# A change to a kernel

A Trainium2 kernel in raw Bass. Each change is traced through the code before it is run; then its result is given, and at the end why.

## The inputs

From the reference program:

~~~python
D_MODEL = 1024
BATCH = 1
SEQ = 512
DEPTH = 2
N_META = 16
BLOCK = 128
N_FRONT = BLOCK - N_META
ROPE_THETA = 500000.0
ROT_FRAC_DIV = 4
EPS = 1e-6
NEG_INF = -1e30
D_FF = 2816
DIFF_HEADS = 4
DIFF_HEAD_DIM = 64
DIFF_V_DIM = 2 * DIFF_HEAD_DIM
DIFF_EPS = 1e-5
MLA_HEADS = 4
MLA_NOPE = 128
MLA_ROPE = 64
MLA_V = 128
MLA_Q_RANK = 256
MLA_KV_RANK = 256
SWA_HEADS = 16
SWA_KV_HEADS = 2
SWA_GROUP = SWA_HEADS // SWA_KV_HEADS
SWA_HEAD_DIM = 64
WINDOW = 128
N_EVEN = (DEPTH + 1) // 2
N_ODD = DEPTH // 2
DIFF_QK_COLS = DIFF_HEADS * 2 * DIFF_HEAD_DIM
DIFF_V_COLS = DIFF_HEADS * DIFF_V_DIM
AB_SPLITS = (DIFF_QK_COLS,
             2 * DIFF_QK_COLS,
             2 * DIFF_QK_COLS + DIFF_V_COLS,
             2 * DIFF_QK_COLS + DIFF_V_COLS + MLA_Q_RANK,
             2 * DIFF_QK_COLS + DIFF_V_COLS + MLA_Q_RANK + MLA_KV_RANK)
AB_IN_COLS = AB_SPLITS[-1] + MLA_ROPE
AB_OUT_COLS = DIFF_V_COLS + MLA_HEADS * MLA_V
SWA_Q_COLS = SWA_HEADS * SWA_HEAD_DIM
~~~

The reference program's inputs, by name, type and shape:

~~~text
x: float32 [1, 512, 1024]
meta_tokens: float32 [16, 1024]
ffn1_norm: float32 [2, 1024]
ffn1_w_gate: float32 [2, 1024, 2816]
ffn1_w_up: float32 [2, 1024, 2816]
ffn1_w_down: float32 [2, 2816, 1024]
mix_norm: float32 [2, 1024]
ab_w_in: float32 [1, 1024, 2112]
diff_lambda_q1: float32 [1, 64]
diff_lambda_k1: float32 [1, 64]
diff_lambda_q2: float32 [1, 64]
diff_lambda_k2: float32 [1, 64]
diff_subln: float32 [1, 128]
mla_q_norm: float32 [1, 256]
mla_w_uq: float32 [1, 256, 768]
mla_kv_norm: float32 [1, 256]
mla_w_ukv: float32 [1, 256, 1024]
ab_w_out: float32 [1, 1024, 1024]
swa_w_qkv: float32 [1, 1024, 1280]
swa_b_qkv: float32 [1, 1280]
swa_sinks: float32 [1, 16]
swa_w_out: float32 [1, 1024, 1024]
swa_b_out: float32 [1, 1024]
ffn2_norm: float32 [2, 1024]
ffn2_w_gate: float32 [2, 1024, 2816]
ffn2_w_up: float32 [2, 1024, 2816]
ffn2_w_down: float32 [2, 2816, 1024]
final_norm: float32 [1024]
~~~

## The kernel

This version passes the check below. Parts that the changes do not touch are left out, as marked.

~~~python
from contextlib import ExitStack
import numpy as np
import concourse.bass as bass
from concourse import mybir
F32 = mybir.dt.float32
F32R = mybir.dt.float32r
BF16 = mybir.dt.bfloat16
ACT = mybir.ActivationFunctionType
ALU = mybir.AluOpType
AX = mybir.AxisListType
P = 128
D = 1024
KD = D // P
META = 16
SEQ = 512
T = META + SEQ
HALF_T = T // 2
F = 2816
FH = F // P // 2
# ... lines 20 to 25 left out
SH, SD = 16, 64
KT_MAX = FH
ZEROED = {"ab": 8, "late": 12, "swa": 16}
TILE_START = [0] + [META + P * i for i in range(4)]
# ... lines 30 to 35 left out
N_ROW = 4 * 64 + SH
# ... lines 37 to 45 left out
    def ps(self, pair):
        return pair[:, 0:len(self.chunks), 0:self.width]
    def sb(self, row):
        return row[:, self.first:T].rearrange("p (c n) -> p c n", c=len(self.chunks))
    def ps_at(self, pair, token, n):
        bank = (token - self.first) // self.width
        col = (token - self.first) % self.width
        return pair[:, bank, col:col + n]
ALL = Span(0)
OUT = Span(META)
class Tile:
    def __init__(self, kind, dst, index=0, k=KD, src="x", bias=None):
        self.kind, self.dst, self.index = kind, dst, index
        self.k, self.src, self.bias = k, src, bias
        self.jobs = []
        self.beats = None
class Item:
    def __init__(self, kind, i, hd, g, p):
        self.kind, self.i, self.hd, self.g, self.p = kind, i, hd, g, p
# ... lines 65 to 73 left out
        self.width = META + P * i if i else P
        self.chunks = ([(0, 0, self.width)] if self.width <= 512 else
                       [(c, c * HALF_T, HALF_T) for c in range(2)])
def ab_units():
    units = [[Tile("low_rank", "craw", i)] for i in range(4)]
    units += [[Tile("rope_m", "kr")]]
    uq = [Tile("plain", "mqn", i, 2, "cq") for i in range(4)]
    uq += [Tile("rope_m", "mqr", i, 2, "cq") for i in range(2)]
    ukv = [Tile("plain", "mkn", i, 2, "ckv") for i in range(4)]
    ukv += [Tile("value", "mv", i, 2, "ckv") for i in range(4)]
    units += [uq[0:3], uq[3:6], ukv[0:4], ukv[4:8]]
# ... lines 85 to 97 stand in the diff
    if which == "ab":
        for kind, g0 in (("mla", 0), ("diff", 5)):
            items += [Item(kind, i, hd, g0 + hd, i - 1) for hd in range(4) for i in range(1, 5)]
            items += [Item(kind, 0, hd, g0 + 4, hd) for hd in range(4)]
# ... lines 102 to 104 left out
def beats_of(items):
    beats = [{} for _ in range(len(items) + 6)]
    for it in items:
# ... lines 108 to 119 left out
        for step, beat in steps.items():
            assert step not in beats[beat]
            beats[beat][step] = it
    while not beats[-1]:
        beats.pop()
# ... lines 125 to 131 stand in the diff
        for k, n in zip(ks, tiles_each):
            at["o"] += n
            unit_k.append(k)
            unit_last.append(at["o"] - 1)
        stages.append(st)
# ... lines 137 to 144 left out
        st.update(last=True, norm=at["norm"], sq0=at["sq"])
        at["sq"] += KD
    def ffn(n, span):
        at["gated"] = 2 * FH * (n + 1)
        for half in range(2):
            first = half == 0
            units("gu", [KD] * 2 * FH, [1] * 2 * FH, w0=(2 * n + half) * 2 * FH, f0=(2 * n + half) * FH,
                  norm=at["norm"], span=span, stats=stats(span, at["sq"]) if first else None)
            st = units("dn", [FH] * KD, [1] * KD, k=FH, span=span, scale=0.5, weights="dn",
                       w0=(2 * n + half) * KD, act_lo=(2 * n + half + 1) * FH, last=False)
        splits_h(st)
    def projections(which, its_units):
        st = units("proj", [sum(t.k for t in ts) for ts in its_units], [len(ts) for ts in its_units],
                   which=which, units=its_units, norm=at["norm"], act_lo=at["gated"], stats=stats(ALL, at["sq"]))
        flat = [t for ts in its_units for t in ts]
# ... lines 160 to 164 left out
        for n, t in enumerate(flat):
# ... lines 166 to 170 left out
            if t.kind == "low_rank":
                at["sq"] += 1
                at["low"] += 1
                t.sq, t.low = at["sq"], at["low"]
                if t.index % 2:
                    t.jobs.append(("columns", at["a"], at["sq"]))
                    at["a"] += 1
# ... lines 178 to 185 stand in the diff
        tiles = {(t.dst, t.index): t for t in flat}
        items = attention_items(which)
        in_pair = [None, None]
        for m, it in enumerate(items):
# ... lines 190 to 208 left out
                it.after = None, tiles["dk", it.hd], tiles["dv", it.hd]
            elif it.kind == "swa" and it.i == 1:
                it.after = None, tiles["sq", it.hd], tiles["sv", 0]
            it.before = [items[m - k] if m >= k else None for k in range(5)]
        att["g"] = items[-1].g + 1
        st.update(flat=flat, items=items, beats=beats_of(items), groups=att["g"])
    def out_projection(weights, span, bias):
        st = units("dn", [KD] * KD, [1] * KD, k=KD, span=span, scale=1.0, bias=bias,
                   weights=weights, w0=0, act_lo=None, o_lo=att["g"])
        splits_h(st)
    def overlap(early, shared):
        proj, dn = stages[-2:]
# ... lines 221 to 237 left out
    stages.append(dict(kind="final", stats=stats(OUT, at["sq"])))
    return stages, unit_k, unit_last
def build(nc, x_t, w_gu, w_dn, w_ab, w_uq, w_ukv, w_abo, w_swa, w_swo, params, row, consts,
          tables, masks, out):
    stages, unit_k, unit_last = plan()
    ab, swa = (st for st in stages if st["kind"] == "proj")
    stats_of_ab = ab["stats"]["r"]
    ctx = ExitStack()
    with ctx:
        cursor = [(nc.sbuf_base + 31) // 32 * 32]
        def place(name, shape, dt, at=None):
            n = int(np.prod(shape[1:])) * (2 if dt == BF16 else 4)
            offset = cursor[0] if at is None else at
            if at is None:
                cursor[0] = (offset + n + 31) // 32 * 32
            return nc.alloc_sbuf_tensor_at(name, shape, dt, offset=offset)
        ROW = T * 4
# ... lines 255 to 260 left out
        act_lo = place("act_lo", [P, FH, T], F32R)
        raw = place("raw", [P, 2, KT_MAX * P], F32)
        w_hi = place("w_hi", [P, 2, KT_MAX * P], F32R)
        w_lo = place("w_lo", [P, 2, KT_MAX * P], F32R)
        at_square = cursor[0]
        square = place("square", [P, T], F32)
# ... lines 267 to 280 stand in the diff
        row_sum = place("row_sum", [P, 2, 8], F32)
        inv_sum = place("inv_sum", [P, 2, 8], F32)
        coef = place("coef", [P, 2], F32)
        sink_s = place("sink_s", [P, 8], F32)
        sink_e = place("sink_e", [P, 8], F32)
        neg_sink = place("neg_sink", [P, 16], F32)
# ... lines 287 to 294 stand in the diff
        pt_ab = place("pt_ab", [P, 2, 5 * P], F32, cursor[0] - 2 * ROW)
        cursor[0] += 2 * 5 * P * 4 - 2 * ROW
        cos_p, sin_p, cos_m, sin_m = (tab[:, i, :] for i in range(4))
        at_att = cursor[0]
# ... lines 299 to 305 left out
        kr = [(att[3], att[8])]
        first_squares = att[4:12]
        dq = att[0:3] + att[15:16]
        dk = [(att[i], att[i + 1]) for i in (4, 6, 9, 11)]
        dv = place("dv", [P, 5, 512], F32, at_att + 19 * ROW)
        mv = place("mv", [P, 5, 512], F32, at_att + 19 * ROW + 10240)
        sq = place("sq", [P, 8, T], F32, at_att)
        sq = [sq[:, i, :] for i in range(8)]
        sk = [place("sk", [P, T], F32, at_att + 8 * ROW)]
# ... lines 315 to 317 left out
        sk_win = place("sk_win", [P, 2, 4, 2 * P + META], F32, at_att + 9 * ROW + 29 * P * 4)
        dest = {"dq": dq, "dk": dk, "kr": kr, "mqn": mqn, "mqr": mqr, "mkn": mkn, "dv": dv,
                "mv": mv, "sq": sq, "sk": sk, "sv": sv}
        craw = place("craw", [P, 4, T], F32, at_act + 4 * ROW)
        pre = place("pre", [P, T], F32, at_act + 8 * ROW)
        turned = place("turned", [P, T], F32, at_act + 9 * ROW)
# ... lines 324 to 333 left out
        tiles_ps = [ctx.enter_context(nc.psum_tensor(f"tile{i}", [P, 2, 512], F32)) for i in range(2)]
        aux_ps = [ctx.enter_context(nc.psum_tensor(f"aux{i}", [P, 2, 512], F32)) for i in range(2)]
# ... lines 336 to 340 left out
        def sem(name):
            return ctx.enter_context(nc.semaphore(name))
        consts_in, tables_in, params_in = sem("consts_in"), sem("tables_in"), sem("params_in")
        h_in = [sem(f"h_in{i}") for i in range(4)]
        landed = [sem("landed0"), sem("landed1")]
        hi_ready = sem("hi_ready")
        lo_ready = sem("lo_ready")
        tile_full = sem("tile_full")
        tile_out = sem("tile_out")
        aux_full = sem("aux_full")
        aux_out = sem("aux_out")
# ... lines 352 to 360 left out
        act_lo_ready = sem("act_lo_ready")
        lam_ready = sem("lam_ready")
        lam_exp = sem("lam_exp")
# ... lines 364 to 369 stand in the diff
        exp_done = sem("exp_done")
        mix_ready = sem("mix_ready")
        pt_full = sem("pt_full")
# ... lines 373 to 384 left out
        zeroed = sem("zeroed")
# ... lines 386 to 391 left out
        def _(sp):
            sp.dma_start(raw[:, 0, 0:KD * P], w_gu[0, :, :]).then_inc(landed[0], 16)
            sp.dma_start(par[:, :], params).then_inc(params_in, 16)
            for part in range(4):
                ks = slice(part * KD // 4, (part + 1) * KD // 4)
                sp.dma_start(h[:, ks, :], x_t[:, ks, :]).then_inc(h_in[part], 16)
# ... lines 398 to 404 stand in the diff
                with sp.Fori(first, last) as i:
                    for c in range(2):
                        sp.wait_ge(lo_ready, i * 2 + (u0 + c - 1))
# ... lines 408 to 429 stand in the diff
            sp.wait_ge(stored, 16 * KD)
        @block.tensor
        def _(pe):
            def product(pair, span, blk, slot, x_hi, x_lo, start, stop):
                wh = w_hi[:, slot, blk * P:(blk + 1) * P]
                wl = w_lo[:, slot, blk * P:(blk + 1) * P]
                for n, (w, x) in enumerate(((wh, x_hi), (wh, x_lo), (wl, x_hi))):
                    for bank, t0 in span.chunks:
                        mm = pe.matmul(pair[:, bank, 0:span.width], w, x[:, t0:t0 + span.width],
                                       start=start and n == 0, stop=stop and n == 2)
                return mm
            def stats_columns(a, span, sq_done):
                pe.wait_ge(summed, sq_done)
                if a >= 2:
                    pe.wait_ge(aux_out, a - 1)
                for j, t0 in enumerate(span.stat_starts):
                    mm = pe.matmul(aux_ps[a % 2][:, 0, j:j + 1], square_sum[:, t0:t0 + P], one_col,
                                   start=True, stop=True)
                mm.then_inc(aux_full, 1)
            def stats_spread(a, span, r):
                pe.wait_ge(rstd_ready, r + 1)
                if a >= 2:
                    pe.wait_ge(aux_out, a - 1)
                for j, t0 in enumerate(span.stat_starts):
                    mm = pe.matmul(span.ps_at(aux_ps[a % 2], t0, P),
                                   rstd[:, j:j + 1].to_broadcast([P, P]), ident, start=True, stop=True)
                mm.then_inc(aux_full, 1)
            def gate_up(st):
                u0, o0, span, norm, s = st["u0"], st["o0"], st["span"], st["norm"], st["stats"]
                first = 0
                if s:
                    for c in range(2):
                        pe.wait_ge(lo_ready, u0 + c + 1)
                        if o0 + c >= 2:
                            pe.wait_ge(tile_out, o0 + c - 1)
                        for k in range(KD):
                            if c == 0:
                                pe.wait_ge(xg_lo_ready, KD * norm + k + 1)
                            mm = product(tiles_ps[(o0 + c) % 2], span, k, (u0 + c) % 2,
                                         xg_hi[:, k, :], xg_lo[:, k, :], k == 0, k == KD - 1)
                            if c == 1 and k == KD // 2:
                                stats_spread(s["a"] + 1, span, s["r"])
# ... lines 472 to 478 stand in the diff
                    for c in range(2):
                        pe.wait_ge(lo_ready, f * 2 + (u0 + c + 1))
                        pe.wait_ge(tile_out, f * 2 + (o0 + c - 1))
                        for k in range(KD):
                            mm = product(tiles_ps[(o0 + c) % 2], span, k, (u0 + c) % 2,
                                         xg_hi[:, k, :], xg_lo[:, k, :], k == 0, k == KD - 1)
                        mm.then_inc(tile_full, 1)
            def down(st):
                u0, o0, span, nk = st["u0"], st["o0"], st["span"], st["k"]
                if st["act_lo"]:
                    pe.wait_ge(act_lo_ready, st["act_lo"] - 1)
                else:
                    pe.wait_ge(o_lo, st["o_lo"])
                    rest = [k for k in range(nk) if k not in st["early"]]
                    for c in range(2):
                        for k in rest:
                            mm = product(tiles_ps[(o0 + c) % 2], span, k, (u0 + c) % 2,
                                         act_hi[:, k, :], act_lo[:, k, :], False, k == rest[-1])
                        mm.then_inc(tile_full, 1)
                with pe.Fori(0 if st["act_lo"] else 1, KD // 2) as i:
                    for c in range(2):
                        pe.wait_ge(lo_ready, i * 2 + (u0 + c + 1))
                        pe.wait_ge(tile_out, i * 2 + (o0 + c - 1))
                        for k in range(nk):
                            if k == nk - 1 and c == 0 and st["act_lo"]:
                                pe.wait_ge(act_lo_ready, st["act_lo"])
                            mm = product(tiles_ps[(o0 + c) % 2], span, k, (u0 + c) % 2,
                                         act_hi[:, k, :], act_lo[:, k, :], k == 0, k == nk - 1)
                        mm.then_inc(tile_full, 1)
            def early_blocks(proj, blocks):
                st = proj["out"]
                for c, k in blocks:
                    if k == st["early"][0]:
                        pe.wait_ge(lo_ready, st["u0"] + c + 1)
# ... lines 513 to 519 stand in the diff
                            act_hi[:, k, :], act_lo[:, k, :], k == st["early"][0], False)
            def auxiliary(jobs, pair=None):
                for what, a, of in jobs:
                    if what == "columns":
                        stats_columns(a, ALL, of)
                    elif what == "spread":
                        stats_spread(a, ALL, of)
                    else:
                        if of.bias is None:
                            pe.wait_ge(tile_out, of.o + 1)
                        else:
                            pe.wait_ge(biased, of.biased)
# ... lines 532 to 540 stand in the diff
                                pe.transpose(to[:, 0, (j - 1) * P:j * P],
                                             pre[:, TILE_START[j]:TILE_START[j] + P], ident)
                            mm = pe.transpose(to[:, 1, 0:P], pre[:, 0:P], ident)
                        mm.then_inc(aux_full, 1)
            def scores(it):
                q0 = TILE_START[it.i]
                if it.after:
                    plain, rope, value = it.after
                    if plain:
                        pe.wait_ge(tile_out, plain.o + 1)
                        pe.wait_ge(aux_out, plain.jobs[0][1] + 1)
                    pe.wait_ge(rope_done, rope.rope)
                    pe.wait_ge(aux_out, value.jobs[0][1] + 1)
                for c, (x, pair, before) in enumerate(it.sets):
# ... lines 555 to 557 left out
                    if it.kind == "swa":
                        lo = 0 if it.i > 1 else P
# ... lines 560 to 618 left out
            def turn_output(it):
# ... lines 620 to 626 left out
                mm.then_inc(o_turned, 1)
# ... lines 628 to 643 left out
            def projections(st):
                s, beats = st["stats"], iter(st["beats"])
                n = 0
                for at, its_tiles in enumerate(st["units"]):
                    u = st["u0"] + at
                    pe.wait_ge(lo_ready, u + 1)
                    blk = 0
                    for t in its_tiles:
                        if t.beats is None:
                            pe.wait_ge(tile_out, t.o - 1)
# ... lines 654 to 660 stand in the diff
                            src_hi, src_lo, k0 = xg_hi, xg_lo, 0
                        else:
                            src_hi, src_lo, k0 = act_hi, act_lo, 0 if t.src == "cq" else 2
                            pe.wait_ge(low_lo_ready, k0 + 2)
                        for k in range(t.k):
                            if n == 0:
                                pe.wait_ge(xg_lo_ready, KD * st["norm"] + k + 1)
                            mm = product(pair, ALL, blk, u % 2, src_hi[:, k0 + k, :],
# ... lines 669 to 677 left out
                        mm.then_inc(tile_full, 1)
# ... lines 679 to 818 left out
                for at, its_tiles in enumerate(st["units"]):
# ... lines 820 to 846 left out
        def _(dve):
            steps = [0]
            def step(ins):
                steps[0] += 1
                ins.then_inc(vec_step, 1)
                dve.wait_ge(vec_step, steps[0])
# ... lines 853 to 856 left out
            def residual_lo(norm, d, span):
                dve.wait_ge(xg_hi_ready, d + (norm * KD + 1))
                cols = slice(span.first, T)
                dve.scalar_tensor_tensor(
# ... lines 861 to 864 left out
                    op0=ALU.mult, op1=ALU.subtract).then_inc(xg_lo_ready, 1)
            def residual_square(sq0, d, span):
                row = h[:, bass.ds(d, 1), span.first:T].rearrange("p a n -> p (a n)")
                dve.wait_ge(summed, d + sq0)
                dve.tensor_tensor(square[:, span.first:T], row, row, ALU.mult).then_inc(squared, 1)
            def stats_mean(a, span, n_features):
                dve.wait_ge(aux_full, a + 1)
                n = len(span.stat_starts)
                dve.tensor_scalar(mean_sq[:, 0:n], aux_ps[a % 2][:, 0, 0:n], 1.0 / n_features, EPS,
                                  ALU.mult, ALU.add).then_inc(aux_out, 1)
            def stats_take(a, span, dst):
                dve.wait_ge(aux_full, a + 1)
                dve.tensor_copy(span.sb(dst[:, :]), span.ps(aux_ps[a % 2])).then_inc(aux_out, 1)
                dve.wait_ge(aux_out, a + 1)
            split_lo(0, KD)
            dve.wait_ge(params_in, 16)
            for d in range(KD):
                dve.wait_ge(h_in[d // 2], 16)
                residual_lo(0, d, ALL)
                if d:
                    dve.wait_ge(squared, d + 1)
                    so_far = first_squares[0] if d == 1 else square_sum
                    if d > 1:
                        dve.wait_ge(summed, d - 1)
# ... lines 889 to 898 stand in the diff
            ins.then_inc(lam_ready, 1)
            dve.wait_ge(lam_exp, 1)
            step(dve.tensor_tensor(lam[:, 4:5], lam[:, 3:4], lam[:, 2:3], ALU.subtract))
# ... lines 902 to 908 stand in the diff
                if s:
                    stats_mean(s["a"], span, D)
                    stats_take(s["a"] + 1, span, rbc)
                def feature(f, i, ks):
                    pair = [tiles_ps[(o0 + c) % 2] for c in range(2)]
                    dve.wait_ge(tile_full, i * 2 + (o0 + 1))
                    dve.tensor_tensor(span.sb(g_buf[:, :]), span.ps(pair[0]), span.sb(rbc[:, :]), ALU.mult
                                      ).then_inc(tile_out, 1)
                    split_lo(u0 + 2, ks[0], i)
                    dve.wait_ge(tile_full, i * 2 + (o0 + 2))
                    dve.tensor_tensor(span.sb(u_buf[:, :]), span.ps(pair[1]), span.sb(rbc[:, :]), ALU.mult
                                      ).then_inc(tile_out, 1)
                    dve.wait_ge(silu_ready, i + (f0 + 1))
                    dve.wait_ge(tile_out, i * 2 + (o0 + 2))
# ... lines 923 to 933 left out
            def down(st):
                u0, o0, span = st["u0"], st["o0"], st["span"]
                def pair(i, ks):
                    for c in range(2):
                        d = i * 2 + c
                        row = span.sb(h[:, bass.ds(d, 1), :].rearrange("p a n -> p (a n)"))
                        ps = span.ps(tiles_ps[(o0 + c) % 2])
                        dve.wait_ge(tile_full, i * 2 + (o0 + c + 1))
                        if st["weights"] == "dn":
                            ins = dve.scalar_tensor_tensor(out=row, in0=ps, scalar=0.5, in1=row,
                                                           op0=ALU.mult, op1=ALU.add)
                        elif st["bias"]:
                            ins = dve.scalar_tensor_tensor(out=row, in0=ps, scalar=par[:, bass.ds(d + C_BOUT, 1)],
                                                           in1=row, op0=ALU.add, op1=ALU.add)
                        else:
                            ins = dve.tensor_tensor(row, ps, row, ALU.add)
                        ins.then_inc(tile_out, 1)
                        if st["last"]:
                            dve.wait_ge(tile_out, i * 2 + (o0 + c + 1))
# ... lines 953 to 955 left out
                        if st["last"] and st["norm"] < NORMS - 1:
                            residual_lo(st["norm"], d, span)
                if st["act_lo"] is None:
                    dve.wait_ge(lo_ready, u0 + 2)
# ... lines 960 to 965 stand in the diff
                    if what == "columns":
                        stats_mean(a, ALL, 256)
# ... lines 968 to 1003 stand in the diff
                        cols = slice(of.index * P, (of.index + 1) * P)
                        dve.wait_ge(aux_full, a + 1)
                        dve.tensor_copy(dst[0:META, 0, cols], src[0:META, 1, 0:P])
                        dve.tensor_copy(dst[:, 1:5, cols],
                                        src[:, 0, :].rearrange("p (j n) -> p j n", j=4)
                                        ).then_inc(aux_out, 1)
            def maxima(it):
                for c, (x, pair, _) in enumerate(it.sets):
                    slot = scores_ps[pair]
                    dve.wait_ge(scores_full, x + 1)
                    if it.kind == "swa":
                        lo = 0 if it.i > 1 else P
# ... lines 1016 to 1018 left out
                        dve.scalar_tensor_tensor(out=neg_max[:, it.g % 2, k], in0=row_max[:, it.g % 2, k],
                                                 scalar=-it.scale,
                                                 in1=neg_sink[:, 2 * it.hd:2 * it.hd + 2],
                                                 op0=ALU.mult, op1=ALU.min).then_inc(max_ready, 1)
                    else:
                        k = 2 * it.p + c
                        src, axis = ((slot[:, 0, 0:it.width], AX.X) if len(it.chunks) == 1 else
                                     (slot[:, :, 0:HALF_T], AX.XY))
                        step(dve.tensor_reduce(row_max[:, it.g % 2, k:k + 1], src, axis, ALU.max))
                        dve.tensor_scalar(neg_max[:, it.g % 2, k:k + 1], row_max[:, it.g % 2, k:k + 1],
# ... lines 1029 to 1035 stand in the diff
            def combine(it):
                k = 2 * it.p
                dve.wait_ge(exp_done, it.sets[1][0] + 1)
                step(dve.reciprocal(coef[:, 0:1], row_sum[:, it.g % 2, k + 1:k + 2]))
                step(dve.scalar_tensor_tensor(out=coef[:, 1:2], in0=row_sum[:, it.g % 2, k:k + 1],
# ... lines 1041 to 1045 left out
                dve.scalar_tensor_tensor(out=mix[:, it.m % 2, 0:w], in0=e_diff[it.m % 2][1][:, 0:w],
                                         scalar=coef[:, 1:2], in1=e_diff[it.m % 2][0][:, 0:w],
                                         op0=ALU.mult, op1=ALU.add).then_inc(mix_ready, 1)
            def normalise(it):
                sums = row_sum[:, it.g % 2, :]
                if it.kind == "swa":
                    dve.wait_ge(sink_exp, it.hd + 1)
# ... lines 1053 to 1097 left out
            def projections(st):
# ... lines 1099 to 1102 left out
                for at, its_tiles in enumerate(st["units"]):
                    u = st["u0"] + at
                    for t in its_tiles:
# ... lines 1106 to 1109 left out
                        if t.kind in ("rope_p", "rope_m", "value"):
                            dst = pre
                        else:
                            dst = dest[t.dst][t.index]
                        r = rbcs[t.src]
                        if dst is pre and turned_last:
                            dve.wait_ge(rope_done, turned_last)
                        dve.tensor_tensor(ALL.sb(dst[:, :]), ALL.ps(pair), ALL.sb(r[:, :]), ALU.mult
                                          ).then_inc(tile_out, 1)
                        if t.bias is not None:
                            col = C_BQKV + t.bias
                            dve.wait_ge(tile_out, t.o + 1)
                            dve.tensor_scalar(pre[:, :], pre[:, :], par[:, col:col + 1], None, ALU.add
                                              ).then_inc(biased, 1)
                            dve.wait_ge(biased, t.biased)
                        if t.beats and t.beats[1][0]:
                            beat(next(beats))
                        if t is its_tiles[-1] and t.beats is None:
                            split_lo(u + 2, unit_k[u + 2])
                        if t.kind == "low_rank":
                            col = (C_QN, C_QN + 1, C_KVN, C_KVN + 1)[t.index]
                            dve.wait_ge(low_hi_ready, t.low)
                            dve.scalar_tensor_tensor(out=act_lo[:, t.index, :], in0=craw[:, t.index, :],
# ... lines 1133 to 1138 stand in the diff
                            beat(next(beats))
                for steps in beats:
                    beat(steps)
            dve.wait_ge(tables_in, 16)
            for st in stages:
# ... lines 1144 to 1149 left out
                else:
# ... lines 1151 to 1153 left out
                    for d in range(KD):
                        col = (NORMS - 1) * KD + d
                        dve.scalar_tensor_tensor(out=final[:, d, META:T], in0=h[:, d, META:T],
                                                 scalar=par[:, col:col + 1], in1=rbc[:, META:T],
                                                 op0=ALU.mult, op1=ALU.mult).then_inc(final_ready, 1)
        @block.gpsimd
        def _(pool):
# ... lines 1161 to 1177 left out
            def zeros(*rows):
                for row in rows:
                    zero_steps[0] += 1
                    pool.memset(row, 0.0).then_inc(zeroed, 1)
                    pool.wait_ge(zeroed, zero_steps[0])
# ... lines 1183 to 1200 left out
            def projections(st, taken):
                beats = iter(st["beats"])
                for at, its_tiles in enumerate(st["units"]):
                    u = st["u0"] + at
                    for t in its_tiles:
# ... lines 1206 to 1210 left out
                        if t.beats:
                            for _ in t.beats[0]:
                                beat(next(beats))
                            split_lo(u + 2, unit_k[u + 2])
                            for there in t.beats[1]:
                                if there:
                                    beat(next(beats))
# ... lines 1218 to 1224 stand in the diff
                if s:
                    rstd_of(s["a"], s["r"], len(s["span"].stat_starts))
                    taken = s["a"] + 1
                if st["kind"] == "proj":
                    pool.wait_ge(act_lo_ready, st["act_lo"])
# ... lines 1230 to 1234 left out
                if st["kind"] == "dn" and st["last"]:
                    if not st["act_lo"]:
                        pool.wait_ge(o_lo, st["o_lo"])
                    sum_squares(st["sq0"], KD, st["span"], taken)
                elif st["kind"] == "proj":
                    taken = projections(st, taken)
# ... lines 1241 to 1254 stand in the diff
        inv = np.power(f(500000.0), -np.arange(0, width, 2, dtype=f) / f(width)).astype(f)
        ang = pos[:, None] * inv[None, :]
        cos, sin = np.cos(ang).astype(f), np.sin(ang).astype(f)
        for p in range(P):
# ... lines 1259 to 1265 stand in the diff
    masks = np.concatenate([np.eye(P), np.where(k > q, 0.0, MASKED), np.where(k <= q, 0.0, MASKED)],
                           axis=1).astype(mybir.dt.np(BF16))
    return con, tab, masks
def kernel(**inputs):
# ... lines 1270 to 1272 left out
    def units(w):
# ... lines 1274 to 1287 left out
    w_ab = np.concatenate([cut[3], cut[4], cut[5], cut[5]] + by_head, axis=1)
# ... lines 1289 to 1307 left out
    row = np.concatenate([x["diff_lambda_q1"][0], x["diff_lambda_k1"][0], x["diff_lambda_q2"][0],
                          x["diff_lambda_k2"][0], x["swa_sinks"][0].reshape(2, 8).T.reshape(-1)])
    tokens = np.concatenate([x["meta_tokens"], x["x"][0]], axis=0)
    con, tab, masks = shape_constants()
# ... lines 1312 to 1327 left out
~~~

## The check

Each version is built for the chip and then run in the instruction-level simulator with its race detector on. The run must end, and the outputs must be finite and agree with the reference within bounds. A version can fail by a data race, a semaphore race, a deadlock, NaN or inf, wrong values, a read of memory that it has not written, or a refusal by the build. The simulator fills memory that was never written with NaN and refuses most reads of bytes that still belong to an earlier tile.

## Change 1, to the kernel above

~~~diff
--- before.py
+++ after.py
@@ -85,13 +85,16 @@
     for i in range(4):
         units += [[Tile("rope_p", "dq", i)], [Tile("rope_p", "dk", i)], [Tile("value", "dv", i)]]
     for n, unit in enumerate(units[9:]):
-        unit[0].beats = [(), (True, True)] if n == 0 else [(4,), (True, True)] if n < 9 else [(), (True, True)]
+        if unit[0].kind == "value":
+            unit[0].beats = [(4,) if n < 9 else (), (True, True)]
+        else:
+            unit[0].beats = [(3, 6) if 0 < n < 9 else (4,), (True, False)]
     return units
 def swa_units():
     units = [[Tile("rope_p", "sk", bias=0)], [Tile("value", "sv", bias=1)]]
     units += [[Tile("rope_p", "sq", i, bias=2 + i)] for i in range(8)]
     for n, unit in enumerate(units[2:]):
-        unit[0].beats = [(), (False, False)] if n == 0 else [(2, 5), (True, True)]
+        unit[0].beats = [(), (False, False)] if n == 0 else [(2, 4, 6), (True, False)]
     return units
 def attention_items(which):
     items = []
@@ -125,7 +128,7 @@
     return beats
 def plan():
     unit_k, unit_last, stages = [], [], []
-    at = dict(o=0, a=0, r=0, sq=KD, norm=0, rope=0, bias=0, low=0)
+    at = dict(o=0, a=0, r=0, sq=KD, norm=0, rope=0, bias=0, low=0, swap=0)
     att = dict(n=0, x=0, t=0, mix=0, g=0)
     def units(kind, ks, tiles_each, **more):
         st = dict(kind=kind, u0=len(unit_k), o0=at["o"], **more)
@@ -178,8 +181,12 @@
             elif t.kind in ("rope_p", "rope_m"):
                 at["rope"] += 1
                 t.rope = at["rope"]
-                t.jobs.append(("rotate", at["a"], t))
-                at["a"] += 1
+                if t.kind == "rope_m":
+                    t.jobs.append(("rotate", at["a"], t))
+                    at["a"] += 1
+                else:
+                    at["swap"] += 1
+                    t.swap = at["swap"]
             elif t.kind == "value":
                 t.jobs.append(("turn", at["a"], t))
                 at["a"] += 1
@@ -267,14 +274,17 @@
         at_square_sum = cursor[0]
         square_sum = place("square_sum", [P, T], F32)
         rbc = place("rbc", [P, T], F32)
-        con = place("con", [P, 3 * P + 2], F32)
+        con = place("con", [P, 2 * P + 2], F32)
         mask_bf = place("mask_bf", [P, 3 * P], BF16)
         par = place("par", [P, N_PARAMS], F32)
-        rows = place("rows", [P, N_ROW], F32)
+        sinks = place("sinks", [P, SH], F32)
+        at_swapped = cursor[0]
+        swapped = place("swapped", [P, T], F32)
+        lambdas = place("lambdas", [P, 256], F32, at_swapped)
+        lam_prod = place("lam_prod", [P, 64], F32, at_swapped + 1024)
         mean_sq = place("mean_sq", [P, 8], F32)
         rstd = place("rstd", [P, 8], F32)
         lam = place("lam", [P, 8], F32)
-        lam_prod = place("lam_prod", [P, 64], F32)
         gain_sub = place("gain_sub", [P, 1], F32)
         neg_max = place("neg_max", [P, 2, 8], F32)
         row_max = place("row_max", [P, 2, 8], F32)
@@ -287,8 +297,8 @@
         o_ms = place("o_ms", [P, 4], F32)
         o_mse = place("o_mse", [P, 4], F32)
         o_rstd = place("o_rstd", [P, 4], F32)
-        ident, rot_p, rot_m = con[:, 0:P], con[:, P:2 * P], con[:, 2 * P:3 * P]
-        one_col, minus_half = con[:, 3 * P:3 * P + 1], con[:, 3 * P + 1:3 * P + 2]
+        ident, rot_m = con[:, 0:P], con[:, P:2 * P]
+        one_col, minus_half = con[:, 2 * P:2 * P + 1], con[:, 2 * P + 1:2 * P + 2]
         ident_bf, window_bf = mask_bf[:, 0:P], mask_bf[:, P:3 * P]
         causal_bf = mask_bf[:, 2 * P:3 * P]
         tab = place("tab", [P, 4, T], F32)
@@ -364,6 +374,7 @@
         low_hi_ready = sem("low_hi_ready")
         low_lo_ready = sem("low_lo_ready")
         biased = sem("biased")
+        swap_in = sem("swap_in")
         rope_done = sem("rope_done")
         scores_full = sem("scores_full")
         max_ready = sem("max_ready")
@@ -398,7 +409,8 @@
             sp.dma_start(raw[:, 1, 0:KD * P], w_gu[1, :, :]).then_inc(landed[1], 16)
             sp.dma_start(con[:, :], consts).then_inc(consts_in, 16)
             sp.dma_start(mask_bf[:, :], masks).then_inc(consts_in, 16)
-            sp.dma_start(rows[:, :], row.partition_broadcast(P)).then_inc(consts_in, 16)
+            sp.dma_start(lambdas[:, :], row[0:256].partition_broadcast(P)).then_inc(consts_in, 16)
+            sp.dma_start(sinks[:, :], row[256:N_ROW].partition_broadcast(P)).then_inc(consts_in, 16)
             sp.dma_start(tab[:, :, :], tables).then_inc(tables_in, 16)
             sources = {"dn": w_dn, "abo": w_abo, "swo": w_swo}
             def load_pairs(src, w0, u0, k, first, last):
@@ -408,22 +420,41 @@
                         sp.dma_start(raw[:, (u0 + c) % 2, 0:k * P],
                                      src[bass.ds(i * 2 + (w0 + c), 1), :, :].rearrange("a p n -> (a p) n")
                                      ).then_inc(landed[(u0 + c) % 2], 16)
+            def swap(t):
+                if t.bias is None:
+                    sp.wait_ge(tile_out, t.o + 1)
+                else:
+                    sp.wait_ge(biased, t.biased)
+                if t.rope > 1:
+                    sp.wait_ge(rope_done, t.rope - 1)
+                for start in (0, 64):
+                    for to, frm in ((0, 8), (8, 0)):
+                        sp.dma_start(swapped[start + to:start + to + 8, :], pre[start + frm:start + frm + 8, :]
+                                     ).then_inc(swap_in, 16)
             for st in stages:
                 if st["kind"] == "gu":
                     load_pairs(w_gu, st["w0"], st["u0"], KD, 0 if st["u0"] else 1, FH)
                 elif st["kind"] == "dn":
-                    load_pairs(sources[st["weights"]], st["w0"], st["u0"], st["k"], 0, KD // 2)
-                elif st["kind"] == "proj" and st["which"] == "swa":
-                    load_pairs(w_swa, 0, st["u0"], KD, 0, 5)
+                    load_pairs(sources[st["weights"]], st["w0"], st["u0"], st["k"],
+                               0 if st["act_lo"] else 2, KD // 2)
                 elif st["kind"] == "proj":
                     u0 = st["u0"]
-                    load_pairs(w_ab, 0, u0, KD, 0, 2)
-                    for n, src in ((4, w_ab[4, :, :]), (5, w_uq[0, :, :]), (6, w_uq[1, :, :]),
-                                   (7, w_ukv[0, :, :]), (8, w_ukv[1, :, :])):
-                        sp.wait_ge(lo_ready, u0 + n - 1)
-                        sp.dma_start(raw[:, (u0 + n) % 2, 0:unit_k[u0 + n] * P], src
-                                     ).then_inc(landed[(u0 + n) % 2], 16)
-                    load_pairs(w_ab, 5, u0 + 9, KD, 0, 6)
+                    if st["which"] == "ab":
+                        loads = ([w_ab[n, :, :] for n in range(5)] + [w_uq[n, :, :] for n in range(2)] +
+                                 [w_ukv[n, :, :] for n in range(2)] + [w_ab[n, :, :] for n in range(5, 17)])
+                    else:
+                        loads = [w_swa[n, :, :] for n in range(10)]
+                    loads += [sources[st["out"]["weights"]][n, :, :] for n in range(4)]
+                    loaded = 0
+                    for n, its_tiles in enumerate(st["units"] + [None]):
+                        while loaded < min(n + 4, len(loads)):
+                            u = u0 + loaded
+                            sp.wait_ge(lo_ready, u - 1)
+                            sp.dma_start(raw[:, u % 2, 0:unit_k[u] * P], loads[loaded]).then_inc(landed[u % 2], 16)
+                            loaded += 1
+                        for t in its_tiles or []:
+                            if t.kind == "rope_p":
+                                swap(t)
             for d in range(KD):
                 sp.wait_ge(final_ready, d + 1)
                 sp.dma_start(out[:, d, :], final[:, d, META:T]).then_inc(stored, 16)
@@ -472,7 +503,7 @@
                         mm.then_inc(tile_full, 1)
                         if c == 0:
                             if norm == 0:
-                                pe.wait_ge(consts_in, 48)
+                                pe.wait_ge(consts_in, 64)
                             stats_columns(s["a"], span, s["sq"])
                     first = 1
                 with pe.Fori(first, FH) as f:
@@ -513,7 +544,8 @@
                         pe.wait_ge(o_lo, st["early_o_lo"])
                         if (st["o0"] + c) % 2 == 0:
                             pe.wait_ge(tile_out, st["o0"])
-                            pe.wait_ge(aux_out, proj["flat"][-1].jobs[-1][1] + 1)
+                            if proj["flat"][-1].jobs:
+                                pe.wait_ge(aux_out, proj["flat"][-1].jobs[-1][1] + 1)
                         else:
                             pe.wait_ge(exp_done, proj["last_set"] + 1)
                     product(tiles_ps[(st["o0"] + c) % 2], st["span"], k, (st["u0"] + c) % 2,
@@ -532,9 +564,8 @@
                         pe.wait_ge(aux_out, a - 1)
                         to = pair or aux_ps[a % 2]
                         if what == "rotate":
-                            rot = rot_p if of.kind == "rope_p" else rot_m
                             for bank, t0 in ALL.chunks:
-                                mm = pe.matmul(to[:, bank, 0:HALF_T], rot, pre[:, t0:t0 + HALF_T],
+                                mm = pe.matmul(to[:, bank, 0:HALF_T], rot_m, pre[:, t0:t0 + HALF_T],
                                                start=True, stop=True)
                         else:
                             for j in range(1, 5):
@@ -654,7 +685,7 @@
                             pair = tiles_ps[t.o % 2]
                         else:
                             pe.wait_ge(tile_out, t.o)
-                            if n and st["flat"][n - 1].beats is not None:
+                            if n and st["flat"][n - 1].beats is not None and st["flat"][n - 1].jobs:
                                 pe.wait_ge(aux_out, st["flat"][n - 1].jobs[-1][1] + 1)
                             pair = tiles_ps[0]
                         if t.src == "x":
@@ -889,10 +920,10 @@
                     dve.tensor_tensor(square_sum[:, :], so_far[:, :], first_squares[d][:, :], ALU.add
                                       ).then_inc(summed, 2 if d == KD - 1 else 1)
             split_lo(1, KD)
-            dve.wait_ge(consts_in, 48)
+            dve.wait_ge(consts_in, 64)
             for n in range(2):
-                step(dve.tensor_tensor(lam_prod[:, :], rows[:, 128 * n:128 * n + 64],
-                                       rows[:, 128 * n + 64:128 * n + 128], ALU.mult))
+                step(dve.tensor_tensor(lam_prod[:, :], lambdas[:, 128 * n:128 * n + 64],
+                                       lambdas[:, 128 * n + 64:128 * n + 128], ALU.mult))
                 ins = dve.tensor_reduce(lam[:, n:n + 1], lam_prod[:, :], AX.X, ALU.add)
                 if n == 0:
                     step(ins)
@@ -902,7 +933,8 @@
             step(dve.tensor_scalar(lam[:, 5:6], lam[:, 4:5], LAMBDA_INIT, None, ALU.subtract))
             step(dve.tensor_scalar(gain_sub[:, :], par[:, C_SUBLN:C_SUBLN + 1], 1.0 - LAMBDA_INIT, None,
                                    ALU.mult))
-            step(dve.tensor_scalar(neg_sink[:, :], rows[:, 256:256 + SH], -1.0, None, ALU.mult))
+            step(dve.memset(swapped[:, :], 0.0))
+            step(dve.tensor_scalar(neg_sink[:, :], sinks[:, :], -1.0, None, ALU.mult))
             def gate_up(st):
                 u0, o0, f0, span, s = st["u0"], st["o0"], st["f0"], st["span"], st["stats"]
                 cols = slice(span.first, T)
@@ -960,6 +992,37 @@
                 with dve.Fori(0, KD // 2 - 1) as i:
                     pair(i, (st["k"], st["k"]))
                 pair(KD // 2 - 1, unit_k[u0 + KD:u0 + KD + 2])
+            def place_turned(t, part):
+                dst = dest[t.dst][t.index]
+                if t.dst in ("dk", "kr", "sk"):
+                    dve.wait_ge(zeroed, ZEROED["swa" if t.dst == "sk" else "late"
+                                               if t.dst == "dk" and t.index > 1 else "ab"])
+                if t.dst in ("dk", "kr"):
+                    dve.tensor_tensor(dst[0][0:64, :], part[0:64, :], turned[0:64, :], ALU.add)
+                    dve.tensor_tensor(dst[1][64:P, :], part[64:P, :], turned[64:P, :], ALU.add
+                                      ).then_inc(rope_done, 1)
+                elif t.dst == "sk":
+                    step(dve.tensor_tensor(dst[:, :], part[:, :], turned[:, :], ALU.add))
+                    for kv in range(2):
+                        half = slice(64 * kv, 64 * (kv + 1))
+                        dve.tensor_copy(sk_win[half, kv, :, 2 * P:2 * P + META],
+                                        dst[half, 0:META].unsqueeze(1).to_broadcast([64, 4, META]))
+                        for i in range(1, 5):
+                            lo = 0 if i > 1 else P
+                            k0 = TILE_START[i] - P + lo
+                            cp = dve.tensor_copy(sk_win[half, kv, i - 1, lo:2 * P],
+                                                 dst[half, k0:k0 + 2 * P - lo])
+                    cp.then_inc(rope_done, 1)
+                else:
+                    dve.tensor_tensor(dst[:, :], part[:, :], turned[:, :], ALU.add
+                                      ).then_inc(rope_done, 1)
+            def rotate_partial(t):
+                if t.bias is None:
+                    dve.wait_ge(tile_out, t.o + 1)
+                dve.tensor_tensor(turned[:, :], pre[:, :], cos_p, ALU.mult)
+                dve.wait_ge(swap_in, 64 * t.swap)
+                step(dve.tensor_tensor(swapped[:, :], swapped[:, :], sin_p, ALU.mult))
+                place_turned(t, swapped)
             def auxiliary(jobs, pair=None):
                 for what, a, of in jobs:
                     src = pair or aux_ps[a % 2]
@@ -968,36 +1031,13 @@
                     elif what == "spread":
                         stats_take(a, ALL, rbc_q if of == stats_of_ab + 1 else rbc_kv)
                     elif what == "rotate":
-                        cos, sin = (cos_p, sin_p) if of.kind == "rope_p" else (cos_m, sin_m)
-                        dst = dest[of.dst][of.index]
-                        if of.dst in ("dk", "kr", "sk"):
-                            dve.wait_ge(zeroed, ZEROED["swa" if of.dst == "sk" else "late"
-                                                       if of.dst == "dk" and of.index > 1 else "ab"])
                         dve.wait_ge(tile_out, of.o + 1)
-                        step(dve.tensor_tensor(turned[:, :], pre[:, :], cos, ALU.mult))
+                        step(dve.tensor_tensor(turned[:, :], pre[:, :], cos_m, ALU.mult))
                         dve.wait_ge(aux_full, a + 1)
-                        dve.tensor_tensor(ALL.sb(pre[:, :]), ALL.ps(src), ALL.sb(sin), ALU.mult
+                        dve.tensor_tensor(ALL.sb(pre[:, :]), ALL.ps(src), ALL.sb(sin_m), ALU.mult
                                           ).then_inc(aux_out, 1)
                         dve.wait_ge(aux_out, a + 1)
-                        if of.dst in ("dk", "kr"):
-                            dve.tensor_tensor(dst[0][0:64, :], pre[0:64, :], turned[0:64, :], ALU.add)
-                            dve.tensor_tensor(dst[1][64:P, :], pre[64:P, :], turned[64:P, :], ALU.add
-                                              ).then_inc(rope_done, 1)
-                        elif of.dst == "sk":
-                            step(dve.tensor_tensor(dst[:, :], pre[:, :], turned[:, :], ALU.add))
-                            for kv in range(2):
-                                half = slice(64 * kv, 64 * (kv + 1))
-                                dve.tensor_copy(sk_win[half, kv, :, 2 * P:2 * P + META],
-                                                dst[half, 0:META].unsqueeze(1).to_broadcast([64, 4, META]))
-                                for i in range(1, 5):
-                                    lo = 0 if i > 1 else P
-                                    k0 = TILE_START[i] - P + lo
-                                    cp = dve.tensor_copy(sk_win[half, kv, i - 1, lo:2 * P],
-                                                         dst[half, k0:k0 + 2 * P - lo])
-                            cp.then_inc(rope_done, 1)
-                        else:
-                            dve.tensor_tensor(dst[:, :], pre[:, :], turned[:, :], ALU.add
-                                              ).then_inc(rope_done, 1)
+                        place_turned(of, pre)
                     else:
                         dst = dest[of.dst]
                         dve.wait_ge(zeroed, ZEROED["swa" if of.dst == "sv" else "ab"])
@@ -1029,7 +1069,7 @@
                                           -it.scale, None, ALU.mult).then_inc(max_ready, 1)
                 if it.kind == "swa" and it.last:
                     dve.wait_ge(max_ready, it.sets[0][0] + 1)
-                    two = rows[:, 256 + 2 * it.hd:258 + 2 * it.hd].unsqueeze(1).to_broadcast([P, 4, 2])
+                    two = sinks[:, 2 * it.hd:2 * it.hd + 2].unsqueeze(1).to_broadcast([P, 4, 2])
                     dve.tensor_tensor(sink_s[:, :].rearrange("p (i v) -> p i v", v=2),
                                       neg_max[:, it.g % 2, :].rearrange("p (i v) -> p i v", v=2),
                                       two, ALU.add).then_inc(sink_sum, 1)
@@ -1133,6 +1173,8 @@
                                                      scalar=par[:, col:col + 1], in1=act_hi[:, t.index, :],
                                                      op0=ALU.mult, op1=ALU.subtract).then_inc(low_lo_ready, 1)
                         auxiliary(t.jobs, None if t.beats is None else tiles_ps[0])
+                        if t.kind == "rope_p":
+                            rotate_partial(t)
                         if t.kind in ("rope_p", "rope_m"):
                             turned_last = t.rope
                         if t.beats and t.beats[1][1]:
@@ -1218,7 +1260,7 @@
                 for steps in beats:
                     beat(steps)
                 return taken
-            pool.wait_ge(consts_in, 48)
+            pool.wait_ge(consts_in, 64)
             taken = 0
             for st in stages:
                 s = st.get("stats")
@@ -1241,14 +1283,12 @@
     return nc
 def shape_constants():
     f = np.float32
-    rot = np.zeros((2, P, P), f)
-    for n, half, width in ((0, 8, 16), (1, 32, 64)):
-        for start in (0, 64):
-            for j in range(half):
-                rot[n, start + half + j, start + j] = -1.0
-                rot[n, start + j, start + half + j] = 1.0
-    con = np.concatenate([np.eye(P, dtype=f), rot[0], rot[1], np.ones((P, 1), f),
-                          np.full((P, 1), -0.5, f)], axis=1)
+    rot = np.zeros((P, P), f)
+    for start in (0, 64):
+        for j in range(32):
+            rot[start + 32 + j, start + j] = -1.0
+            rot[start + j, start + 32 + j] = 1.0
+    con = np.concatenate([np.eye(P, dtype=f), rot, np.ones((P, 1), f), np.full((P, 1), -0.5, f)], axis=1)
     tab = np.zeros((P, 4, T), f)
     pos = np.arange(T, dtype=f)
     for n, width in ((0, 16), (1, 64)):
@@ -1259,7 +1299,8 @@
             d = p % 64
             if d < width:
                 tab[p, 2 * n] = cos[:, d % (width // 2)]
-                tab[p, 2 * n + 1] = sin[:, d % (width // 2)]
+                sign = -1 if n == 0 and d < width // 2 else 1
+                tab[p, 2 * n + 1] = sign * sin[:, d % (width // 2)]
             else:
                 tab[p, 2 * n] = 1.0
     q, k = np.arange(P)[:, None], np.arange(P)[None, :]
~~~

### Trace

1. The diff, hunk by hunk.
 - `ab_units`/`swa_units`: which beats run inside a product and which after it.
 - `plan`: counter `swap`; `rope_p` tiles get no job and no `a` index.
 - SBUF: `con` loses 128 columns, `rows` becomes `sinks` plus `lambdas`; new `swapped`; `lambdas` and `lam_prod` alias it.
 - `rot_p` goes; `one_col` and `minus_half` move down.
 - `swap_in` is added; `consts_in` totals 64.
 - SP: new load loop, four swap DMAs per `rope_p` tile, the first four out-projection units loaded early.
 - PE: job-less tiles skip the `aux_out` waits.
 - DVE: `place_turned`, `rotate_partial`, a memset of `swapped`; sink reads renamed.
 - Host: one rotation matrix; sign folded into `sin_p`.

2. Beat counts. Ab before: 2 for n=0, 3 for n=1..8, 2 for n=9..11, total 32. After: n=0 has (4,) plus one = 2; n=1,3,4,6,7 have (3,6) plus one = 3; values n=2,5,8 have 3; n=9,10,11 have 2. Total 32, and the count at each unit's end is unchanged. SWA: four per unit for seven units, before and after. Does a diff head start before its tiles? Diff items begin at item 20; hd 1 needs n=5, which ends at 17 beats; hd 2 (item 28) needs n=8, ending at 26; hd 3 (item 32) comes after all 32. If no item begins before its own index, none is early; the mapping lines 108-119 are left out. SWA beats are still consumed after sq0, and unit n=1 still ends at four.

3. Ab n=0 now runs its first beat at k=4 of dq0's product rather than after it. Are its PSUM slots free? PE has already executed `pe.wait_ge(tile_out, t.o)`, so every earlier tile is drained. `scores` also waits for `rope_done` and the value's `aux_out`. If PE issued mv3's transposes later than k=4 there could be a cycle; the lines placing them (669-677) are left out. This stays a residual risk.

4. Constants. Four DMAs add 16 each: con, mask_bf, lambdas, sinks = 64. The three printed waits of PE, DVE and Pool say 64. Any ACT wait on `consts_in` is not printed. `row[0:256]` and `row[256:N_ROW]`, N_ROW = 272, match [P,256] and [P,16]. `con` has 128+128+1+1 = 258 columns on both sides.

5. Aliases. `swapped` is 528*4 = 2112 bytes; `lambdas` covers 0..1023 and `lam_prod` 1024..1279. Can the memset overtake a read? Both products are stepped. The second reduce increments `lam_ready`, and DVE waits for `lam_exp`, which should follow from ACT; several stepped DVE instructions lie between as well. The memset is stepped, so it completes before any later `tile_out` that lets SP write.

6. Space. con -512, rows to sinks -1024, swapped +2112, lam_prod -256: net +320 bytes per partition. The total cannot be formed, since lines 255-260 and 299-305 are left out.

7. Arithmetic. The old matrix gave out[start+j] = -x[start+8+j] and out[start+8+j] = x[start+j]. The DMAs put pre[start+8..] in swapped[start..] and the reverse, and `sign` is -1 for d < 8. These agree. Rows 16..63 and 80..127 hold memset zeros; each in-place product with `sin_p` = 0 keeps them zero. No row stays NaN. The `rope_m` path keeps sign +1 and `rot_m`.

8. One swap, dq0: rope indices are kr 1, mqr 2 and 3, so dq0 is 4, swap 1. SP waits `tile_out` t.o+1 (pre written) and `rope_done` 3. Four DMAs add 64; DVE waits for 64. dk0: `rope_done` 4, then 128. Could next-tile increments fill an earlier count? dk0's DMAs need `rope_done` 4, which DVE signals only after passing 64. The Trainium skill's DMA page warns about a semaphore shared by DMAs in flight; here the wait covers the full total of all four, and no later DMA is in flight.

9. Overwrites. Does DVE rewrite `pre` while a DMA reads it? The next write to `pre` follows `dve.wait_ge(rope_done, turned_last)`, itself behind `swap_in`. Does a DMA write `swapped` while DVE reads it? `rope_done` sits on the last reader; in the `sk` branch the only reader is stepped. With bias, SP waits for `biased`, and DVE has waited for the same value, so the biased data is copied.

10. `turned` is written without a step. Its reader comes after the stepped product on `swapped`. The Trainium skill's Vector engine page says one intervening DVE op, or a semaphore, removes the stale read; here both stand between, and the ScalarE/VectorE queues are strict FIFO. The DVE inputs start at partitions 0 or 64 alike, so operand placement is legal. The 8-partition starts belong to DMAs only.

11. SP ordering, a possible deadlock. Before swap(n), SP loads unit n+3, waiting `lo_ready` u0+n+2, so unit n+1 must be split. That split is made while unit n-1 is processed: by Pool after `beats[0]` of n-1, or by DVE before that tile's rotation. Neither needs swap(n).
 - sk, n=0: load 3 needs unit 1, split in the previous stage.
 - sv, n=1: load 4 needs unit 2, split by DVE in unit 0 before `rotate_partial`.
 - dq0, n=9: load 12 needs unit 10, split at mv3's unit.
 - dv3, n=20: load 23 needs out unit 0 (index 21), split in unit 19.
 - n=21: load 24 needs index 22, split in unit 20. No cycle.

12. Load lists. Ab: 5+2+2+12 = 21, plus four out units. SWA: 10+4. The following `dn` starts at i=2, unit 4, waiting u0+3, the same formula. FFN `dn` stages have nonzero `act_lo` and start at 0. Each load still waits for its slot's previous split.

13. PSUM. A `rope_p` tile with beats leaves `tiles_ps[0]` after its `tile_out`, and the next tile waits `tile_out` t.o. After dv tiles the `aux_out` wait stays, since `jobs` is non-empty. sq7 has no job, and the early blocks wait `tile_out` st["o0"]. The removed `a` indices vanish from plan, PE and DVE together, so the a-1 waits count consistently. `scores` indexes jobs only on the `plain` and `value` entries of `it.after`, not on `rope`.

14. Weighing: no printed line yields a fault. The riskiest new access is the DMA write of `swapped` while DVE multiplies in place; `sp.wait_ge(rope_done, t.rope - 1)` closes it on one side and `dve.wait_ge(swap_in, 64 * t.swap)` on the other. What remains is the hidden place of mv3's transposes against the k=4 beat, and 320 bytes of space. The forecast is a pass.

Verdict before the run: it passes the check (chance of passing: 77 in 100).

### Result

The version passed the check.

## Why change 1 passed

A near version read memory that it had not written, or went out of bounds:

~~~text
RuntimeError: Attempt to read data for sbuf tensor swapped_64 (id: 21) accessed memory that's potentially conflicting with
  - lambdas_65 (line 260, 
~~~

From that version to this one:

~~~diff
--- before.py
+++ after.py
@@ -934,4 +934,5 @@
             step(dve.tensor_scalar(gain_sub[:, :], par[:, C_SUBLN:C_SUBLN + 1], 1.0 - LAMBDA_INIT, None,
                                    ALU.mult))
+            step(dve.memset(swapped[:, :], 0.0))
             step(dve.tensor_scalar(neg_sink[:, :], sinks[:, :], -1.0, None, ALU.mult))
             def gate_up(st):
@@ -1260,5 +1261,4 @@
                     beat(steps)
                 return taken
-            pool.memset(swapped[:, META * 24:T], 0.0) if False else None
             pool.wait_ge(consts_in, 64)
             taken = 0
~~~

The weakest place is the set of `swapped` rows that no DMA ever writes. `swap` moves only 8-row blocks, so per half only rows 0 to 15 arrive; rows 16..63 and 80..127 do not. Yet `dve.tensor_tensor(swapped[:, :], swapped[:, :], sin_p, ALU.mult)` reads all 128 rows. Those bytes were placed under `lambdas` (first 1024 of 2112 bytes) and `lam_prod` (next 256); the rest was never written.

What keeps it right is `step(dve.memset(swapped[:, :], 0.0))`, issued after the lambda products have been read and before any `rope_p` tile. It makes `swapped` the owner of every row. `sin_p` is 0 in the undelivered rows, so they stay zero through each in-place product.

The near version lacks that line and has only a memset under `if False`, which never executes. Its message names a read of `swapped_64` that conflicts with `lambdas_65`; the printed part is cut off, so the reading instruction is likely that first product. The deciding rule, refusal of bytes that still belong to an earlier tensor, comes from the check and the message. A zero in `sin_p` is no substitute for a write.

Reuse across tiles is kept by `sp.wait_ge(rope_done, t.rope - 1)` before the DMAs and `dve.wait_ge(swap_in, 64 * t.swap)` before the product. The effect of the missing memset on a chip: not run.

The trace in hindsight. The forecast was right. Step 7 decided it, with step 5: "hold memset zeros" covers the undelivered rows, and the stepped memset comes after the aliased lambda reads. Steps 8, 9 and 11 rightly close the swap traffic: 64 per tile, then 128, with no load waiting on its own swap. Step 14 ranked the DMA against the in-place product as riskiest; the near run broke at initialisation. Step 3 rested on left-out lines for mv3's transposes, and step 6 could not form the space total; step 4 left unprinted ACT waits open. The pass settles that the build finds space and that the run ends without a reported race in the simulator; it does not settle timing on the chip.

To carry over. When a full-tile matmul result is replaced by partial DMAs into a buffer that aliases older data, check that every row the next instruction reads is written under the new name after the old data's last read, even rows later multiplied by zero.
